# A change to a kernel

A Trainium2 kernel in Tile. Each change is traced through the code before it is run; then its result is given, and at the end why.

## The inputs

From the reference program:

~~~python
D_MODEL = 1024
BATCH = 1
SEQ = 256
DEPTH = 1
CONV_CH = 512
CONV_KERNEL = 31
ATTN_HEADS = 4
ATTN_HEAD_DIM = 64
ATTN_V_DIM = 2 * ATTN_HEAD_DIM
ATTN_WIDTH = ATTN_HEADS * ATTN_V_DIM
MIX_WIDTH = CONV_CH + ATTN_WIDTH
IN_COLS = 2 * CONV_CH + 3 * ATTN_WIDTH
N_EXPERTS = 32
TOP_K = 4
D_FF = D_MODEL
SWIGLU_LIMIT = 7.0
SWIGLU_ALPHA = 1.702
Q_BLOCK = 128
ROW_BLOCK = 256
N_MOD = 6
EPS = 1e-5
kernel_name = "hymba_conformer_diffattn_moe_adaln"
_drawn_inputs = setup_inputs
def setup_inputs(seed: int = 0) -> dict:
    key = jax.random.key(seed)
    ks = jax.random.split(key, 24)
    L, D, E = DEPTH, D_MODEL, N_EXPERTS
    n = lambda k, shape, s: jax.random.normal(k, shape, jnp.float32) * s
    return {
        "x": n(ks[0], (BATCH, SEQ, D), 1.0),
        "c": n(ks[1], (BATCH, D), 1.0),
        "w_ada": n(ks[2], (L, D, N_MOD * D), 0.5 * D ** -0.5),
        "b_ada": n(ks[3], (L, N_MOD * D), 0.02),
        "norm1_g": 1.0 + n(ks[4], (L, D), 0.02),
        "w_in": n(ks[5], (L, D, IN_COLS), D ** -0.5),
        "q_norm_g": 1.0 + n(ks[6], (L, ATTN_HEAD_DIM), 0.02),
        "k_norm_g": 1.0 + n(ks[7], (L, ATTN_HEAD_DIM), 0.02),
        "lambda_q1": n(ks[8], (L, ATTN_HEAD_DIM), 0.1),
        "lambda_k1": n(ks[9], (L, ATTN_HEAD_DIM), 0.1),
        "lambda_q2": n(ks[10], (L, ATTN_HEAD_DIM), 0.1),
        "lambda_k2": n(ks[11], (L, ATTN_HEAD_DIM), 0.1),
        "subln_g": 1.0 + n(ks[12], (L, ATTN_V_DIM), 0.02),
        "conv_w": n(ks[13], (L, CONV_KERNEL, CONV_CH), CONV_KERNEL ** -0.5),
        "conv_b": n(ks[14], (L, CONV_CH), 0.02),
        "conv_ln_g": 1.0 + n(ks[15], (L, CONV_CH), 0.02),
        "conv_ln_b": n(ks[16], (L, CONV_CH), 0.02),
        "w_out": n(ks[17], (L, MIX_WIDTH, D), MIX_WIDTH ** -0.5),
        "norm2_g": 1.0 + n(ks[18], (L, D), 0.02),
        "w_router": n(ks[19], (L, D, E), D ** -0.5),
        "b_router": n(ks[20], (L, E), 0.01),
        "w_gate_up": n(ks[21], (L, E, D, 2 * D_FF), D ** -0.5),
        "b_gate_up": n(ks[22], (L, E, 2 * D_FF), 0.02),
        "w_down": n(ks[23], (L, E, D_FF, D), D_FF ** -0.5),
        "b_down": n(jax.random.fold_in(key, 99), (L, E, D), 0.02),
    }
def setup_inputs(seed=0):
    import zlib
    import numpy as np
    out = dict(_drawn_inputs(seed))
    spreads = {}
    factors = {'norm1_g': 6.111,
     'q_norm_g': 8.0,
     'k_norm_g': 8.0,
     'lambda_q1': 3.524,
     'lambda_k1': 8.0,
     'lambda_q2': 8.0,
     'subln_g': 7.83,
     'conv_b': 8.0,
     'conv_ln_g': 8.0,
     'conv_ln_b': 8.0,
     'norm2_g': 3.878,
     'b_router': 4.593,
     'b_gate_up': 8.0,
     'b_down': 8.0}
    for name, (base, spread) in spreads.items():
        noise = np.random.default_rng([zlib.crc32(name.encode()), seed]).standard_normal(out[name].shape)
        drawn = base * np.exp(spread * noise) if base else spread * noise
        out[name] = __import__('jax').numpy.asarray(drawn.astype(out[name].dtype))
    for name, factor in factors.items():
        out[name] = (out[name] * factor).astype(out[name].dtype)
    return out
~~~

## The kernel

This version passes the check below. Parts that the changes do not touch are left out, as marked.

~~~python
import concourse.bass as bass
import concourse.tile as tile
from concourse import mybir
F32 = mybir.dt.float32
BF = mybir.dt.bfloat16
I32 = mybir.dt.int32
AF = mybir.ActivationFunctionType
OP = mybir.AluOpType
AX = mybir.AxisListType
ET = mybir.EngineType
PSUM = bass.MemoryType.PSUM
T = 256
NT = 2
KD = 8
NE = 32
EPS = 1e-5
LAM0 = 0.2
SLOPES = [2.0 ** (-2 * (h + 1)) for h in range(4)]
PC = {}
_n = 0
for _name, _w in (("c", 8), ("n1", 8), ("n2", 8), ("bada", 48), ("cw", 124), ("cb", 4), ("lg", 4), ("lb", 4),
                  ("qg", 1), ("kg", 1), ("sg", 1), ("lam", 256), ("br", 32), ("wr", 256)):
    PC[_name] = (_n, _n + _w)
    _n += _w
NPAR = _n
def hybrid_layer(tc, xT_d, par_d, ada_d, win_d, wout_d, bgu_d, bdn_d, wgu_d, wdn_d, out_d):
    nc = tc.nc
    V, A, G, TE = nc.vector, nc.scalar, nc.gpsimd, nc.tensor
    opened = []
    def pool(**kw):
        p = tc.tile_pool(reuse_waits="tile", **kw)
        r = p.__enter__()
        opened.append((r, p))
        return r
    def close(r):
# ... lines 36 to 42 stand in the diff
    nc.sync.dma_start(par, par_d)
    xT = cp.tile([128, KD, T], F32, name="xT")
    for i in range(2):
        nc.sync.dma_start(xT[:, 4 * i:4 * i + 4], xT_d[:, 4 * i:4 * i + 4])
    def pc(name, i=None, j=None):
        a, b = PC[name]
# ... lines 49 to 113 stand in the diff
        y = t.bitcast(F32)
        for i in range(3):
            V.tensor_tensor(u, y, y, OP.mult)
            between()
            V.scalar_tensor_tensor(u, u, -0.5, m, op0=OP.mult, op1=OP.mult)
            between()
            V.scalar_tensor_tensor(r if i == 2 else y, u, 1.5, y, op0=OP.add, op1=OP.mult)
            between()
        return r
    order = tc.manual_schedule(engines={ET.PE, ET.DVE, ET.Activation, ET.SP, ET.Pool})
    order.__enter__()
    zero = mid.tile([128, 512], BF, name="zero")
    V.memset(zero, 0.0)
    identf = cp.tile([128, 128], F32, name="identf")
    V.tensor_scalar(identf, dgrid, 0.0, None, op0=OP.is_equal)
# ... lines 129 to 134 stand in the diff
        TE.matmul(pcr[i % 2], zero[:, 0:128], zero, start=True, stop=True)
    cs = mid.tile([128, KD], F32, name="cs")
    A.activation(cs, pc("c"), AF.Sigmoid)
    V.tensor_mul(cs, cs, pc("c"))
    crow = cp.tile([128, 1024], F32, name="crow")
    for h in range(2):
# ... lines 141 to 146 stand in the diff
            w = ADA[s, q][:, i * 1024:i * 1024 + 1024]
            V.scalar_tensor_tensor(w, w, 1.0, crow, op0=OP.mult, op1=OP.mult,
                                   accum_out=modT[:, s, 2 * q + i:2 * q + i + 1])
        if 1 not in halves:
            return
        m = modT[:, s, 2 * q:2 * q + 2]
        V.tensor_add(m, m, pc("bada", 8 * s + 2 * q, 8 * s + 2 * q + 2))
# ... lines 154 to 173 stand in the diff
                A.activation(hT[:, k], hT[:, k], AF.Identity, scale=a1[:, k:k + 1], bias=modT[:, 0, k:k + 1])
# ... lines 175 to 284 stand in the diff
        if t == 0:
            SQ[w] = mid.tile([128, NT, 8], F32, name=f"sq{w}")
        sq = early.tile([128, 512], F32, name="sqq")
        A.activation(sq, PQ[w, t], AF.Square)
        V.tensor_reduce(SQ[w][:, t], sq.rearrange("p (g i) -> p g i", i=64), axis=AX.X, op=OP.add)
    def head_norm(w):
        r = rms_scale(SQ[w].rearrange("p a b -> p (a b)"), 64, 16, f"q{w}")
        for t in range(NT):
            qn = early.tile([128, 8, 64], F32, name="qn", bufs=2)
            V.tensor_mul(qn, PQ[w, t].rearrange("p (g i) -> p g i", i=64),
                         r[:, 8 * t:8 * t + 8, None].to_broadcast([128, 8, 64]))
            PQ[w, t] = qn
    def head_turn(w, t):
        qn = PQ[w, t]
        tp = ps_s.tile([128, 4, 128], F32, name="pt", bufs=2)
# ... lines 300 to 347 stand in the diff
    def head_out(i, **kw):
        sq = early.tile([128, 4, 128], F32, name="sqq")
        A.activation(sq, PO[i], AF.Square)
        ss = mid.tile([128, 4], F32, name="sso", bufs=2)
        V.tensor_reduce(ss, sq, axis=AX.X, op=OP.add)
        ro = rms_scale(ss, 128, 4, f"o{i}", **kw)
        V.tensor_mul(osb[:, 4 * i:4 * i + 4], PO[i], ro[:, :, None].to_broadcast([128, 4, 128]))
    def head_mix(h):
        pt = ps_s.tile([128, NT, 128], F32, name="pt", bufs=2)
        for t in range(NT):
# ... lines 358 to 447 stand in the diff
            o = (k % 2) * 1024 + d * 128
            TE.matmul(po4[d // 2][:, d % 2], WO[i][k // 2][:, o:o + 128], mixT[:, 4 * i + k],
                      start=first and k == 0 and d % 2 == 0, stop=last and k == 3, skip_group_check=True)
# ... lines 451 to 472 stand in the diff
    rv = rms_scale(vs, 1, NT, "c")
    for d in range(2, 5):
        out_proj(d, 1, (2, 3))
    rbc = ps_s.tile([128, T], F32, name="pt", bufs=2)
    for t in range(NT):
        TE.transpose(rbc[:, t * 128:t * 128 + 128], rv[:, t:t + 1].to_broadcast([128, 128]), identf)
# ... lines 479 to 503 stand in the diff
        counter[0] += 1
        return pl.tile([128, 2048], F32, name="w")
    def wchunk(src):
        t = wtile()
        nc.sync.dma_start(t, src)
# ... lines 509 to 516 stand in the diff
    G.memset(ones1, 1.0)
    def residual(d):
        V.scalar_tensor_tensor(x2[:, d], po4[d // 2][:, d % 2], modT[:, 2, d:d + 1], xT[:, d],
                               op0=OP.mult, op1=OP.add)
        S2[d] = late.tile([128, T], F32, name="s2", bufs=2)
        A.activation(S2[d] if d else s2all, x2[:, d], AF.Square)
        if 0 < d < 7:
            G.tensor_tensor(s2all, s2all, S2[d], OP.add)
    def route(d):
        for t in range(NT):
            ts = slice(t * 128, t * 128 + 128)
            TE.matmul(pl[:, t], x2[:, d, ts], wr[:, d], start=d == 0 and t == 0, stop=d == KD - 1,
                      skip_group_check=True)
    def squares(s2, first):
        for t in range(NT):
            TE.matmul(ss2[:, t:t + 1], s2[:, t * 128:t * 128 + 128], ones1, start=first and t == 0, stop=not first,
                      skip_group_check=True)
    def turn_x(t, q):
        px = ps_s.tile([128, 4, 128], F32, name="pt", bufs=2)
        for i in range(4):
# ... lines 537 to 550 stand in the diff
        if d in (6, 7):
            turn_x(d - 6, 0)
    squares(s2all, True)
    route(KD - 1)
    squares(S2[7], False)
    for t in range(NT):
        turn_x(t, 1)
    warm = ps_s.tile([128, 512], F32, name="pt", bufs=2)
    for i in range(8):
        TE.matmul(warm, zero[:, 0:128], zero, start=True, stop=True)
    r2 = rms_scale(ss2, 1024, NT, "2")
    L = cp.tile([128, NT, NE], F32, name="L")
    m8 = cp.tile([128, NT, 8], F32, name="m8")
    mk = cp.tile([128, NT, NE], F32, name="mk")
    eq = mid.tile([128, NT, NE], F32, name="eq")
    need = mid.tile([128, NT], F32, name="need")
    cum = mid.tile([128, NT, NE], F32, name="cum")
    ge = cp.tile([128, NT, NE], F32, name="ge")
    nmx = cp.tile([128, NT], F32, name="nmx")
    gs = cp.tile([128, NT], F32, name="gs")
    mkb = mid.tile([128, NT, NE], BF, name="mkb")
    for t in range(NT):
        V.scalar_tensor_tensor(L[:, t], pl[:, t], r2[:, t:t + 1], rbias, op0=OP.mult, op1=OP.add)
    for t in range(NT):
        V.max(m8[:, t], L[:, t])
    fourth = m8[:, :, 3:4].to_broadcast([128, NT, NE])
    V.tensor_tensor(eq, L, fourth, OP.is_equal)
    V.tensor_tensor(mk, L, fourth, OP.is_gt)
    V.tensor_reduce(need, mk, axis=AX.X, op=OP.add, negate=True)
    for t in range(NT):
        V.tensor_tensor_scan(cum[:, t], eq[:, t], eq[:, t], 0.0, op0=OP.add, op1=OP.max)
    V.tensor_scalar(need, need, 4.0, None, op0=OP.add)
    for t in range(NT):
        V.scalar_tensor_tensor(eq[:, t], cum[:, t], need[:, t:t + 1], eq[:, t], op0=OP.is_le, op1=OP.mult)
    V.tensor_add(mkb, mk, eq)
    pp = ps_s.tile([128, 3, NE], F32, name="pt", bufs=2)
    TE.matmul(pp[:, 0], before, mkb[:, 0], start=True, stop=True)
    TE.matmul(pp[:, 1], onesb, mkb[:, 0], start=True, stop=False)
    TE.matmul(pp[:, 1], before, mkb[:, 1], start=False, stop=True)
    TE.matmul(pp[:, 2], onesb, mkb[:, 0], start=True, stop=False)
    TE.matmul(pp[:, 2], onesb, mkb[:, 1], start=False, stop=True)
    warm = ps_s.tile([128, 512], F32, name="pt", bufs=2)
    for i in range(6):
        TE.matmul(warm, zero[:, 0:128], zero, start=True, stop=True)
    V.tensor_add(mk, mk, eq)
    pos = cp.tile([128, NT, NE], F32, name="pos")
# ... lines 597 to 603 stand in the diff
        if k % 2:
            A.activation(dst, src, AF.Identity, scale=a2[:, k:k + 1], bias=sh2[:, k:k + 1])
        else:
            V.tensor_scalar(dst, src, a2[:, k:k + 1], sh2[:, k:k + 1], op0=OP.mult, op1=OP.add)
    def hots(es, name, weight):
        hot = wk.tile([128, NT, 2, 64], F32, name=name)
        for t in range(NT):
            for i, e in enumerate(es):
                V.tensor_scalar(hot[:, t, i], iota[:, 0:64], pos[:, t, e:e + 1], weight(t, e),
                                op0=OP.is_equal, op1=OP.mult)
        return hot.rearrange("p a b c -> p a (b c)")
    def gate_hots(es):
        return hots(es, "hotg", lambda t, e: ge[:, t, e:e + 1])
    def prep_hot(p):
        PP[p] = hots((2 * p, 2 * p + 1), "hot", lambda t, e: r2[:, t:t + 1])
        XG[p] = wk.tile([128, KD, 128], F32, name="xg", bufs=2)
    def gather(p, q, tag="misc"):
        px = ps_e.tile([128, 4, 128], F32, name=tag)
        for i in range(4):
            k = 4 * q + i
            for t in range(NT):
                TE.matmul(px[:, i], xtok[:, t, k * 128:k * 128 + 128], PP[p][:, t], start=t == 0, stop=t == NT - 1)
        return px
    def gathered(p, q, px):
        for i in range(4):
            affine(XG[p][:, 4 * q + i], px[:, i], 4 * q + i)
    def prep_s(p, hot, tag="pg"):
        px = ps_e.tile([128, NT, 128], F32, name=tag)
        for t in range(NT):
            TE.transpose(px[:, t], hot[:, t], identf)
        S[p] = wk.tile([128, NT, 128], F32, name="s", bufs=2)
        A.activation(S[p], px, AF.Copy)
    def scatter(p):
        for d in range(KD):
            TE.matmul(Y[d // 2][:, d % 2], O[p][:, d * 128:d * 128 + 128], S[p].rearrange("p a b -> p (a b)"),
                      start=False, stop=False, skip_group_check=True)
    def scatter_one(d):
        TE.matmul(Y[d // 2][:, d % 2], O[NE // 2 - 1][0:64, d * 128:d * 128 + 128],
                  S[NE // 2 - 1].rearrange("p a b -> p (a b)")[0:64], start=False, stop=False, skip_group_check=True)
    def bias(e, g, tag=None):
        P = ps_e.tile([128, 512], F32, name=tag or ("pg", "pu")[g])
        for n in range(2):
            o = g * 1024 + n * 512
            TE.matmul(P[64 * n:64 * n + 64], ehot[:, e:e + 1].to_broadcast([96, 64]), b3[:, o:o + 512],
                      start=True, stop=False)
        return P
    def gate_up(P, xg, W, between=None):
        for k in range(KD):
            if between:
                between(k)
            for n in range(2):
                o = (k % 2) * 1024 + n * 512
                TE.matmul(P[64 * n:64 * n + 64], xg[:, k], W[k // 2][:, o:o + 512], start=False, stop=k == KD - 1)
        return P
    def act_g(P, sg=None):
        gp = wk.tile([128, 512], F32, name="gp")
        V.tensor_scalar(gp, P, 7.0, None, op0=OP.min)
        if sg is None:
            sg = wk.tile([128, 512], F32, name="sg")
        A.activation(sg, gp, AF.Sigmoid, scale=1.702)
        V.tensor_mul(sg, gp, sg)
        return sg
    def act_u(P, sg, out=None):
        y = wk.tile([128, 512], F32, name="gp")
        V.tensor_scalar(y, P, -7.0, 7.0, op0=OP.max, op1=OP.min)
        out = y if out is None else out
        V.scalar_tensor_tensor(out, y, 1.0, sg, op0=OP.add, op1=OP.mult)
        return out
    def turn(y, yT=None):
        px = ps_e.tile([128, 4, 128], F32, name="pu")
        for j in range(4):
            TE.transpose(px[:, j], y[:, j * 128:j * 128 + 128], identf)
        if yT is None:
            yT = wk.tile([128, 4, 128], F32, name="yT")
        A.activation(yT[:, 0:2], px[:, 0:2], AF.Copy)
        V.tensor_copy(yT[:, 2:4], px[:, 2:4])
        return yT
    def down_part(W, f, n):
        if W is LAST:
# ... lines 683 to 685 left out
    def down(yT, W):
        P = ps_e.tile([128, 512], F32, name="pd")
        for f in range(8):
            for n in range(2):
                half, j = divmod(f, 4)
# ... lines 691 to 693 left out
    def extra_hot(e, b):
        hot = wk.tile([128, NT, 64], F32, name="hx")
        for t in range(NT):
            V.tensor_scalar(hot[:, t], iota[:, 64 * b:64 * b + 64], pos[:, t, e:e + 1], r2[:, t:t + 1],
                            op0=OP.is_equal, op1=OP.mult)
        return hot
    def extra_gate(e, b, W, hot):
        xg = more2.rearrange("p (k s) -> p k s", k=KD)
        for q, tag in enumerate(("misc", "pd")):
# ... lines 703 to 710 left out
        for t in range(NT):
            V.tensor_scalar(hg[:, t], iota[:, None, 64 * b:64 * b + 64].to_broadcast([128, 2, 64]),
                            pos[:, t, e:e + 1], ge[:, t, e:e + 1], op0=OP.is_equal, op1=OP.mult)
        act_g(gate_up(bias(e, 0), xg, W), more3)
        px = ps_e.tile([128, NT, 128], F32, name="misc")
        for t in range(NT):
            TE.transpose(px[:, t], more1[:, t * 128:t * 128 + 128], identf)
        A.activation(more1.rearrange("p (a b) -> p a b", a=NT), px, AF.Copy)
    def extra_up(e, W):
        xg = more2.rearrange("p (k s) -> p k s", k=KD)
        act_u(gate_up(bias(e, 1, "pg"), xg, W), more3, more3)
    def extra_down(W):
        P = down(turn(more3, more2.rearrange("p (a b) -> p a b", a=4)), W)
        V.tensor_copy(more2[0:64], P[0:64])
        A.activation(more2[64:128], P[64:128], AF.Copy)
        for d in range(KD):
            hs = slice(d // 4 * 64, d // 4 * 64 + 64)
            TE.matmul(Y[d // 2][:, d % 2], more2[hs, (d % 4) * 128:(d % 4) * 128 + 128], more1[hs],
                      start=False, stop=False, skip_group_check=True)
# ... lines 730 to 737 left out
    def expert_weights(e, again=False):
# ... lines 739 to 741 left out
        for n in range(2):
            for g in range(2):
# ... lines 744 to 747 left out
                LAST.append(t)
        return gu, LAST
    close(late)
    close(ps_s)
    close(mid)
    wk = pool(name="work", bufs=1, side="left")
    ps_y = pool(name="ps_y", bufs=1, space=PSUM, side="left")
    ps_e = pool(name="ps_e", bufs=1, space=PSUM, side="right")
# ... lines 756 to 763 left out
    PG = bias(0, 0)
    V.tensor_reduce(counts[:, NE:NE + 1], counts[:, :NE], axis=AX.X, op=OP.max)
    V.tensor_scalar(counts[:, NE + 1:], counts[:, NE - 1:NE], 64.0, counts[:, NE:NE + 1], op0=OP.add, op1=OP.max)
    V.tensor_copy(cnt, counts)
    V.tensor_scalar(nmx, m8[:, :, 0], -1.0, None, op0=OP.mult)
    for t in range(NT):
        A.activation(ge[:, t], L[:, t], AF.Exp, bias=nmx[:, t:t + 1])
    V.tensor_mul(ge, ge, mk)
    V.tensor_reduce(gs, ge, axis=AX.X, op=OP.add)
    V.reciprocal(gs, gs)
    V.tensor_mul(ge, ge, gs[:, :, None].to_broadcast([128, NT, NE]))
# ... lines 775 to 777 left out
    def turn_gates(k):
        if k == 6:
            pgt = ps_e.tile([128, T], F32, name="pu")
            for t in range(NT):
                TE.transpose(pgt[0:32, t * 128:t * 128 + 128], ge[:, t], identf)
            V.tensor_copy(gT, pgt[0:32])
    for e in range(NE):
        p, i = divmod(e, 2)
        W, D = expert_weights(e)
        xg = XG[p][:, :, 64 * i:64 * i + 64]
        hx = extra_hot(e, 1)
        sg = act_g(gate_up(PG, xg, W[0:4], None if e else turn_gates))
# ... lines 790 to 814 left out
        if e == 0:
            for d in range(KD):
                TE.matmul(Y[d // 2][:, d % 2], bdn[:, d * 128:d * 128 + 128], gT, start=d % 2 == 0, stop=False,
                          skip_group_check=True)
        if last:
            break
        PG = bias(e + 1, 0)
# ... lines 822 to 859 left out
    with tc.If(late_n > 128):
        for j in range(4):
            TE.matmul(Y[j].rearrange("p a b -> p (a b)"), nil[:, 0:128], nil, start=True, stop=False,
                      skip_group_check=True)
# ... lines 864 to 866 left out
    with tc.If(most_n > 128):
        for e in range(NE):
            n = count(e, every)
            with tc.If(n > 128):
                W, D = expert_weights(e, True)
# ... lines 872 to 880 left out
def kernel(**inputs):
# ... lines 882 to 916 left out
    args = [nc.dram_tensor(k, v.shape, mybir.dt.from_np(v.dtype), kind="ExternalInput").ap()
            for k, v in arrays.items()]
    args.append(nc.dram_tensor("out_0_dram", (128, 8, 256), F32, kind="ExternalOutput").ap())
# ... lines 920 to 924 left out
~~~

## The check

Each version is built for the chip and then run in the instruction-level simulator with its race detector on. The run must end, and the outputs must be finite and agree with the reference within bounds. A version can fail by a data race, a semaphore race, a deadlock, NaN or inf, wrong values, a read of memory that it has not written, or a refusal by the build. The simulator fills memory that was never written with NaN and refuses most reads of bytes that still belong to an earlier tile. Tile gives a tile its slot at its first write; tiles of one tag take their slots in the order in which the code first writes them, while other ready work may be reordered; a deadlock over slots is found when the kernel is built. The race detector takes semaphore waits and drains, with what follows from them, as order. Queue order serves between TensorE's matmuls and transposes, except in the row-tile case below; on another engine it does not order a compute instruction's write after an earlier compute instruction's read, whatever the distance. It also counts as data races, when nothing orders them, two engines on one PSUM bank and 32-partition quadrant, reads included; two matmuls from different row tiles of one tiling mode into one bank and quadrant; and two Pool instructions in which different Q7 cores both read or both write the same 16 partitions, the cores being counted from each operand's start partition. A wait on an engine's compute instruction covers its earlier compute instructions. Most reads of SBUF or PSUM bytes last written under another tensor's name are refused, padding included.

## Change 1, to the kernel above

~~~diff
--- before.py
+++ after.py
@@ -36,7 +36,8 @@
         i = [j for j, (a, _) in enumerate(opened) if a is r][0]
         opened.pop(i)[1].__exit__(None, None, None)
     cp = pool(name="keep", bufs=1, side="left")
-    ringA = pool(name="ringA", bufs=12, side="left")
+    ringA = pool(name="ringA", bufs=8, side="left")
+    ringW = pool(name="ringW", bufs=4, side="left")
     mid = pool(name="mid", bufs=1, side="left")
     early = pool(name="early", bufs=1, side="right")
     par = mid.tile([128, NPAR], F32, name="par")
@@ -49,65 +50,53 @@
         if i is None:
             return par[:, a:b]
         return par[:, a + i:a + (i + 1 if j is None else j)]
-    def chunk(src):
-        t = ringA.tile([128, 2048], F32, name="w")
+    def chunk(src, pl=ringA):
+        t = pl.tile([128, 2048], F32, name="w")
         nc.sync.dma_start(t, src)
         return t
     ADA, WI, WO = {}, {}, {}
-    def mod_product(i):
-        w = ADA[5, i // 2][:, i % 2 * 1024:i % 2 * 1024 + 1024]
-        G.tensor_mul(w, w, crow)
-    def mod_sum(i):
-        w = ADA[5, i // 2][:, i % 2 * 1024:i % 2 * 1024 + 1024]
-        A.activation(w, w, AF.Copy, accum_out=modT[:, 5, i:i + 1])
     def load_ada(s, q):
         ADA[s, q] = chunk(ada_d[s, q])
     pad = early.tile([128, 4, T + 30], F32, name="pad")
     acc = early.tile([128, 4, T], F32, name="acc")
     mean512 = early.tile([128, 128], F32, name="mean512")
     lp = early.tile([128, 2, 64], F32, name="lp")
-    hT = early.tile([128, KD, T], F32, name="hT")
-    pre1 = early.tile([128, T], F32, name="prod", bufs=5)
-    rest = early.tile([128, T], F32, name="rest")
+    sq1 = early.tile([128, KD, T], F32, name="hT")
+    qT = early.tile([128, 4, T], F32, name="qT")
+    kT = early.tile([128, 4, T], F32, name="kT")
+    alibi = early.tile([128, 4, NT, T], BF, name="alibi")
+    bgu = early.tile([NE, 2048], F32, name="s8")
+    vt = early.tile([128, NT, 512], F32, name="vt")
     b3m = early.tile([NE, 2048], BF, name="osb")
     dist = early.tile([128, NT, T], F32, name="sqq")
-    vt = early.tile([128, NT, 512], F32, name="vt")
-    kT = early.tile([128, 4, T], F32, name="kT")
-    bgu = early.tile([NE, 2048], F32, name="s8")
-    sq1 = early.tile([128, KD, T], F32, name="qz")
-    alibi = early.tile([128, 4, NT, T], BF, name="alibi")
     for q in range(4):
         load_ada(1, q)
         load_ada(0, q)
         WI[0, q] = chunk(win_d[q])
         if q == 0:
             nc.sync.dma_start(bgu, bgu_d)
-    for w in range(3):
+    for w in range(2):
         for c in range(2):
             WI[1 + w, c] = chunk(win_d[4 + 2 * w + c])
-        if w < 2:
-            load_ada(4, 2 * w)
-            load_ada(4, 2 * w + 1)
-        if w == 1:
-            load_ada(3, 0)
-            load_ada(3, 1)
-    for s, q in [(3, 2), (3, 3)] + [(2, q) for q in range(4)]:
-        load_ada(s, q)
+    for q in range(4):
+        load_ada(4, q)
+    for c in range(2):
+        WI[3, c] = chunk(win_d[8 + c])
+    diags = [ringW.tile([128, 2048], F32, name="w") for i in range(2)]
+    for s in (3, 2, 5):
+        for q in range(4):
+            load_ada(s, q)
     for i in (1, 0):
-        WO[i] = [chunk(wout_d[i, c]) for c in range(2)]
-    for q in range(4):
-        load_ada(5, q)
+        WO[i] = [chunk(wout_d[i, c], ringW) for c in range(2)]
     dgrid = mid.tile([128, 128], I32, name="dgrid")
     G.iota(dgrid, pattern=[[1, 128]], base=0, channel_multiplier=-1)
     iota = cp.tile([128, T], F32, name="iota")
     G.iota(iota, pattern=[[1, T]], base=1, channel_multiplier=0, allow_small_or_imprecise_dtypes=True)
     G.iota(dist, pattern=[[-128, NT], [1, T]], base=0, channel_multiplier=-1,
            allow_small_or_imprecise_dtypes=True)
-    def rms_scale(ss, n, width, tag, pl=None, between=lambda: None, pre=None, **kw):
-        names = ["prod"] * 4 if pl else [x + tag for x in ("rm", "rr", "rsi", "rsu")]
-        m, r, t, u = [pre if i == 0 and pre is not None else (pl or (cp if tag == "2" and i == 1 else mid)).tile([128, width], I32 if i == 2 else F32,
-                                                                         name=x, **kw)
-                      for i, x in enumerate(names)]
+    def rms_scale(ss, n, width, tag, between=lambda: None):
+        m, r, t, u = [(cp if tag == "2" and i == 1 else mid).tile([128, width], I32 if i == 2 else F32, name=x + tag)
+                      for i, x in enumerate(("rm", "rr", "rsi", "rsu"))]
         V.tensor_scalar(m, ss, 1.0 / n, EPS, op0=OP.mult, op1=OP.add)
         between()
         V.tensor_scalar(t, m.bitcast(I32), -0.5, 1597463007.0, op0=OP.mult, op1=OP.add)
@@ -129,6 +118,10 @@
     V.memset(mean512, 1.0 / 512)
     V.memset(pad[:, :, 0:15], 0.0)
     V.memset(pad[:, :, 15 + T:], 0.0)
+    quad = mid.tile([128, 1], F32, name="quad")
+    V.memset(quad, 0.0)
+    for i in range(4):
+        V.memset(quad[32 * i:32 * i + 1], 1.0)
     ps_c = pool(name="ps_c", bufs=1, space=PSUM, side="right")
     pcr = [ps_c.tile([128, 512], F32, name=f"cr{i}") for i in range(2)]
     for i in range(8):
@@ -141,6 +134,8 @@
         for k in range(4):
             TE.transpose(pcr[h][:, k * 128:k * 128 + 128], cs[:, 4 * h + k:4 * h + k + 1].to_broadcast([128, 128]),
                          identf)
+    for h in range(2):
+        A.activation(crow[:, 512 * h:512 * h + 512], pcr[h], AF.Copy)
     modT = cp.tile([128, 6, KD], F32, name="modT")
     def mod(s, q, halves=(0, 1)):
         for i in halves:
@@ -154,20 +149,30 @@
     for q in range(4):
         part = slice(2 * q, 2 * q + 2)
         A.activation(sq1[:, part], xT[:, part], AF.Square)
-    for h in range(2):
-        A.activation(crow[:, 512 * h:512 * h + 512], pcr[h], AF.Copy)
-    ss1 = ps_c.tile([128, T], F32, name="rb")
+    ssr = ps_c.tile([128, T], F32, name="ss")
     for k in range(KD):
-        TE.matmul(ss1, mean512, sq1[:, k], start=k == 0, stop=k == KD - 1)
-    r1 = rms_scale(ss1, 2, T, "1", early, pre=pre1, bufs=5)
-    pcv = [ps_c.tile([128, 2, T], F32, name=f"cv{j}") for j in range(4)]
+        g = k % 4 * 32
+        TE.matmul(ssr[g:g + 32], mean512[:, 0:32], sq1[:, k], start=k < 4, stop=k > 3)
+    ssrow = mid.tile([128, T], F32, name="ssrow")
+    A.activation(ssrow, ssr, AF.Copy)
+    ss1 = ps_c.tile([128, NT], F32, name="ss")
+    for t in range(NT):
+        TE.matmul(ss1[:, t:t + 1], ssrow[:, t * 128:t * 128 + 128], quad, start=True, stop=True)
     a1 = mid.tile([128, KD], F32, name="a1")
     def scale1(q):
         ks = slice(2 * q, 2 * q + 2)
         V.scalar_tensor_tensor(a1[:, ks], modT[:, 1, ks], 1.0, pc("n1", 2 * q, 2 * q + 2), op0=OP.add, op1=OP.mult)
+    mod(1, 0)
+    scale1(0)
+    r1 = rms_scale(ss1, 2, NT, "1")
+    mod(0, 0)
+    rb = ps_c.tile([128, T], F32, name="rb")
+    for t in range(NT):
+        TE.transpose(rb[:, t * 128:t * 128 + 128], r1[:, t:t + 1].to_broadcast([128, 128]), identf)
+    hT = early.tile([128, KD, T], F32, name="hT")
     def norm_x(q):
         ks = slice(2 * q, 2 * q + 2)
-        G.tensor_mul(hT[:, ks], xT[:, ks], r1[:, None, :].to_broadcast([128, 2, T]))
+        V.tensor_mul(hT[:, ks], xT[:, ks], rb[:, None, :].to_broadcast([128, 2, T]))
     def make_h(q):
         for k in range(2 * q, 2 * q + 2):
             if k % 2:
@@ -175,110 +180,111 @@
             else:
                 V.tensor_scalar(hT[:, k], hT[:, k], a1[:, k:k + 1], modT[:, 0, k:k + 1],
                                 op0=OP.mult, op1=OP.add)
-    def conv_in(q, j, g):
-        for kk in range(2):
-            k = 2 * q + kk
-            o = kk * 1024 + g * 512 + j * 128
-            TE.matmul(pcv[j][:, g], WI[0, q][:, o:o + 128], hT[:, k], start=k == 0 and g == 0,
-                      stop=k == KD - 1, skip_group_check=True)
-    qz = early.tile([128, 2, 4, T], F32, name="qz")
-    norm_x(0)
-    norm_x(1)
-    G.memset(qz, 0.0)
-    norm_x(2)
-    norm_x(3)
-    CUT = 28
-    slow = [(2, i) for i in range(5)]
-    for i in range(31):
-        slow += [(3, i)] + [(2, i + 5)] * (i < 26)
-    slow += [(1, i) for i in range(CUT)]
-    fast = [(j, i) for i in range(31) for j in (1, 0) if j == 0 or i >= CUT]
-    def tap(j, i):
-        return pad[:, j, i:i + T], pc("cw", 31 * j + i)
-    def slow_taps(n):
-        for _ in range(min(n, len(slow))):
-            j, i = slow.pop(0)
-            x, w = tap(j, i)
+    pcv = [ps_c.tile([128, 2, T], F32, name=f"cv{j}") for j in range(4)]
+    def conv_in(q, j):
+        for g in range(2):
+            for kk in range(2):
+                k = 2 * q + kk
+                o = kk * 1024 + g * 512 + j * 128
+                TE.matmul(pcv[j][:, g], WI[0, q][:, o:o + 128], hT[:, k], start=k == 0 and g == 0,
+                          stop=k == KD - 1, skip_group_check=True)
+    JS = (2, 3, 1, 0)
+    todo = [(j, i) for j in JS[:3] for i in range(31)]
+    dtodo, ptodo = list(range(31)), list(range(31))
+    def taps(n):
+        for _ in range(min(n, len(todo))):
+            j, i = todo.pop(0)
+            x, w = pad[:, j, i:i + T], pc("cw", 31 * j + i)
             if i == 0:
-                A.activation(acc[:, j], x, AF.Identity, scale=w, bias=pc("cb", j))
+                V.tensor_scalar(acc[:, j], x, w, pc("cb", j), op0=OP.mult, op1=OP.add)
             else:
-                prod = early.tile([128, T], F32, name="prod", bufs=5)
-                A.activation(prod, x, AF.Copy, scale=w)
-                G.tensor_tensor(acc[:, j], acc[:, j], prod, OP.add)
-    def fast_taps(n):
-        for _ in range(min(n, len(fast))):
-            j, i = fast.pop(0)
-            x, w = tap(j, i)
-            if j == 0 and i == 0:
-                V.tensor_scalar(acc[:, 0], x, w, pc("cb", 0), op0=OP.mult, op1=OP.add)
-            elif i == CUT and j == 1:
-                V.tensor_scalar(rest, x, w, None, op0=OP.mult)
-            else:
-                a = acc[:, 0] if j == 0 else rest
-                V.scalar_tensor_tensor(a, x, w, a, op0=OP.mult, op1=OP.add)
+                V.scalar_tensor_tensor(acc[:, j], x, w, acc[:, j], op0=OP.mult, op1=OP.add)
+    def diag(i):
+        return diags[i // 16][:, i % 16 * 128:i % 16 * 128 + 128]
+    def make_diags(n):
+        for _ in range(min(n, len(dtodo))):
+            i = dtodo.pop(0)
+            A.activation(diag(i), identf, AF.Copy, scale=pc("cw", i))
+    CV = []
+    def pe_taps(n):
+        if not CV:
+            CV.append(ps_s.tile([128, T], F32, name="pc"))
+        for _ in range(min(n, len(ptodo))):
+            i = ptodo.pop(0)
+            TE.matmul(CV[0], diag(i), pad[:, 0, i:i + T], start=i == 0, stop=i == 30)
     tiny = mid.tile([128, 1], F32, name="tiny")
     def table(f):
         A.activation(tiny, identf[:, 0:1], f)
-    for q in range(4):
+    b3 = cp.tile([96, 2048], BF, name="b3")
+    identb = mid.tile([128, 128], BF, name="identb")
+    before = mid.tile([128, 128], BF, name="before")
+    onesb = mid.tile([128, 128], BF, name="onesb")
+    ehot = cp.tile([96, NE], BF, name="ehot")
+    eh = early.tile([96, 3, NE], F32, name="eh")
+    lam = mid.tile([128, 2], F32, name="lam")
+    gq8 = mid.tile([128, 1], F32, name="gq8")
+    sg8 = mid.tile([128, 1], F32, name="sg8")
+    norm_x(0)
+    make_h(0)
+    A.activation(b3[0:32], bgu, AF.Copy)
+    A.activation(dist, dist, AF.Abs)
+    V.tensor_sub(bgu, bgu, b3[0:32])
+    norm_x(1)
+    V.tensor_scalar(identb, dgrid, 0.0, None, op0=OP.is_equal)
+    V.tensor_scalar(before, dgrid, 0.0, None, op0=OP.is_gt)
+    V.memset(onesb, 1.0)
+    for j in JS:
+        conv_in(0, j)
+    mod(1, 1)
+    scale1(1)
+    mod(0, 1)
+    make_h(1)
+    A.activation(b3m, bgu, AF.Copy)
+    for h in range(2):
+        A.activation(alibi[:, h], dist, AF.Copy, scale=-SLOPES[h])
+    norm_x(2)
+    norm_x(3)
+    V.tensor_sub(bgu, bgu, b3m)
+    for j in JS:
+        conv_in(1, j)
+    for q in (2, 3):
         mod(1, q)
         scale1(q)
         mod(0, q)
         make_h(q)
-        if q == 3:
+        if q == 2:
+            A.activation(b3[32:64], b3m, AF.Copy)
+            A.activation(b3[64:96], bgu, AF.Copy)
+            for h in range(2, 4):
+                A.activation(alibi[:, h], dist, AF.Copy, scale=-SLOPES[h])
+            for i in range(3):
+                V.tensor_scalar(eh[:, i], dgrid[:96, :NE], -32.0 * i, None, op0=OP.is_equal)
+            V.tensor_add(eh[:, 0], eh[:, 0], eh[:, 1])
+            V.tensor_add(ehot, eh[:, 0], eh[:, 2])
+            for i in range(2):
+                V.tensor_mul(lp[:, i], pc("lam", 128 * i, 128 * i + 64), pc("lam", 128 * i + 64, 128 * i + 128))
+            V.tensor_reduce(lam, lp, axis=AX.X, op=OP.add)
+            make_diags(12)
+            V.tensor_scalar(gq8, pc("qg"), 0.125, None, op0=OP.mult)
+            V.tensor_scalar(sg8, pc("sg"), 1.0 - LAM0, None, op0=OP.mult)
+        else:
             table(AF.Sigmoid)
-        for j in (2, 3, 1, 0):
-            for g in range(2):
-                conv_in(q, j, g)
+        for j in JS:
+            conv_in(q, j)
             if q == 3:
                 sg = early.tile([128, T], F32, name="sg", bufs=3)
                 A.activation(sg, pcv[j][:, 1], AF.Sigmoid)
                 V.tensor_mul(pad[:, j, 15:15 + T], pcv[j][:, 0], sg)
-                slow_taps((5, 6, 0, 0)[(2, 3, 1, 0).index(j)])
-        if q == 0:
-            b3 = cp.tile([96, 2048], BF, name="b3")
-            A.activation(b3[0:32], bgu, AF.Copy)
-            G.tensor_tensor(bgu, bgu, b3[0:32], OP.subtract)
-            identb = mid.tile([128, 128], BF, name="identb")
-            V.tensor_scalar(identb, dgrid, 0.0, None, op0=OP.is_equal)
-            before = mid.tile([128, 128], BF, name="before")
-            V.tensor_scalar(before, dgrid, 0.0, None, op0=OP.is_gt)
-            onesb = mid.tile([128, 128], BF, name="onesb")
-            V.memset(onesb, 1.0)
-            A.activation(dist, dist, AF.Abs)
-            for h in range(2):
-                A.activation(alibi[:, h], dist, AF.Copy, scale=-SLOPES[h])
-        if q == 1:
-            A.activation(b3m, bgu, AF.Copy)
-            G.tensor_tensor(bgu, bgu, b3m, OP.subtract)
-            A.activation(b3[32:64], b3m, AF.Copy)
-            for h in range(2, 4):
-                A.activation(alibi[:, h], dist, AF.Copy, scale=-SLOPES[h])
-            ehot = cp.tile([96, NE], BF, name="ehot")
-            eh = early.tile([96, 3, NE], F32, name="eh")
-            for i in range(3):
-                V.tensor_scalar(eh[:, i], dgrid[:96, :NE], -32.0 * i, None, op0=OP.is_equal)
-            V.tensor_add(eh[:, 0], eh[:, 0], eh[:, 1])
-            V.tensor_add(ehot, eh[:, 0], eh[:, 2])
-            lam = mid.tile([128, 2], F32, name="lam")
-            for i in range(2):
-                V.tensor_mul(lp[:, i], pc("lam", 128 * i, 128 * i + 64), pc("lam", 128 * i + 64, 128 * i + 128))
-            V.tensor_reduce(lam, lp, axis=AX.X, op=OP.add)
-            gq8 = mid.tile([128, 1], F32, name="gq8")
-            V.tensor_scalar(gq8, pc("qg"), 0.125, None, op0=OP.mult)
-            sg8 = mid.tile([128, 1], F32, name="sg8")
-            V.tensor_scalar(sg8, pc("sg"), 1.0 - LAM0, None, op0=OP.mult)
-        if q == 2:
-            A.activation(b3[64:96], bgu, AF.Copy)
+                taps(4)
     close(ps_c)
     ps_s = pool(name="ps_s", bufs=1, space=PSUM, side="right")
     mixT = mid.tile([128, KD, T], F32, name="mixT")
     pall = early.tile([128, 8, T], F32, name="s8")
     osb = early.tile([128, 8, 128], F32, name="osb")
     PQ, SQ = {}, {}
-    def proj(w, t, ks=range(KD)):
-        if ks[0] == 0:
-            PQ[w, t] = ps_s.tile([128, 512], F32, name="pq", bufs=4)
-        for k in ks:
+    def proj(w, t):
+        PQ[w, t] = ps_s.tile([128, 512], F32, name="pq", bufs=4)
+        for k in range(KD):
             TE.matmul(PQ[w, t], hT[:, k, t * 128:t * 128 + 128],
                       WI[1 + w, k // 4][:, (k % 4) * 512:(k % 4) * 512 + 512], start=k == 0, stop=k == KD - 1)
     def head_squares(w, t):
@@ -300,48 +306,48 @@
         for h in range(4):
             TE.transpose(tp[:, h], qn[:, 2 * h:2 * h + 2].rearrange("p a b -> p (a b)"), identf)
         ts = slice(t * 128, t * 128 + 128)
-        if w == 0:
-            A.activation(qz[0:64, 0, :, ts], tp[0:64], AF.Copy, scale=gq8[0:64])
-            A.activation(qz[64:128, 1, :, ts], tp[64:128], AF.Copy, scale=gq8[64:128])
-        else:
-            A.activation(kT[:, :, ts], tp, AF.Copy, scale=pc("kg"))
+        A.activation((qT, kT)[w][:, :, ts], tp, AF.Copy, scale=(gq8, pc("kg"))[w])
     SC, SM = {}, {}
-    def scores(u):
-        h, t = divmod(u, 2)
-        SC[u] = sp = ps_s.tile([128, 2, T], F32, name="pq", bufs=4)
+    def scores(h):
+        SC[h] = sp = [ps_s.tile([128, NT, T], F32, name="pq", bufs=4) for c in range(2)]
+        for t in range(NT):
+            for c in range(2):
+                cs_ = slice(64 * c, 64 * c + 64)
+                TE.matmul(sp[c][:, t], qT[cs_, h, t * 128:t * 128 + 128], kT[cs_, h], start=t == 0, stop=False,
+                          skip_group_check=True)
         for c in range(2):
-            TE.matmul(sp[:, c], qz[:, c, h, t * 128:t * 128 + 128], kT[:, h], start=c == 0, stop=False,
-                      skip_group_check=True)
-        TE.matmul(sp, identb, alibi[:, h, t, None, :].to_broadcast([128, 2, T]), start=False, stop=True,
-                  skip_group_check=True)
-    def softmax(u):
-        sp = SC.pop(u)
-        nm = early.tile([128, 2], F32, name="nm", bufs=2)
-        V.tensor_reduce(nm, sp, axis=AX.X, op=OP.max, negate=True)
-        p1 = early.tile([128, T], F32, name="sg", bufs=3)
-        sm = early.tile([128, 2], F32, name="smx", bufs=3)
+            TE.matmul(sp[c], identb, alibi[:, h], start=False, stop=True, skip_group_check=True)
+    def softmax(h):
+        sp = SC.pop(h)
+        nm = early.tile([128, 2, NT], F32, name="nm", bufs=2)
         for c in range(2):
-            A.activation(pall[:, u] if c == 0 else p1, sp[:, c], AF.Exp, bias=nm[:, c:c + 1],
-                         accum_out=sm[:, c:c + 1])
-        SM[u] = p1, sm
-    def sums(u):
-        p1, sm = SM[u]
+            V.tensor_reduce(nm[:, c], sp[c], axis=AX.X, op=OP.max, negate=True)
+        p1 = early.tile([128, NT, T], F32, name="p1", bufs=2)
+        sm = early.tile([128, 2, NT], F32, name="smx", bufs=2)
+        for c in range(2):
+            for t in range(NT):
+                A.activation(p1[:, t] if c else pall[:, 2 * h + t], sp[c][:, t], AF.Exp, bias=nm[:, c, t:t + 1],
+                             accum_out=sm[:, c, t:t + 1])
+        SM[h] = p1, sm
+    def difference(h):
+        p1, sm = SM.pop(h)
         V.reciprocal(sm, sm)
-        V.tensor_mul(sm[:, 1:2], sm[:, 1:2], nlam)
-    def difference(u):
-        p1, sm = SM.pop(u)
-        V.tensor_scalar(pall[:, u], pall[:, u], sm[:, 0:1], None, op0=OP.mult)
-        V.scalar_tensor_tensor(pall[:, u], p1, sm[:, 1:2], pall[:, u], op0=OP.mult, op1=OP.add)
+        V.tensor_mul(sm[:, 1], sm[:, 1], nlam.to_broadcast([128, NT]))
+        for t in range(NT):
+            p0 = pall[:, 2 * h + t]
+            V.tensor_scalar(p0, p0, sm[:, 0, t:t + 1], None, op0=OP.mult)
+            V.scalar_tensor_tensor(p0, p1[:, t], sm[:, 1, t:t + 1], p0, op0=OP.mult, op1=OP.add)
     PO = {}
-    def turn_p(u):
-        pt = ps_s.tile([128, NT, 128], F32, name="pt", bufs=2)
-        for kt in range(NT):
-            TE.transpose(pt[:, kt], pall[:, u, kt * 128:kt * 128 + 128], identf)
-        A.activation(pall[:, u], pt.rearrange("p a b -> p (a b)"), AF.Copy)
+    def turn_p(h):
+        for u in (2 * h, 2 * h + 1):
+            pt = ps_s.tile([128, NT, 128], F32, name="pt", bufs=2)
+            for kt in range(NT):
+                TE.transpose(pt[:, kt], pall[:, u, kt * 128:kt * 128 + 128], identf)
+            A.activation(pall[:, u], pt.rearrange("p a b -> p (a b)"), AF.Copy)
     def attend(u):
         h = u // 2
         if u % 4 == 0:
-            PO[u // 4] = ps_s.tile([128, 4, 128], F32, name="po", bufs=2)
+            PO[u // 4] = ps_s.tile([128, 4, 128], F32, name="po")
         po = PO[u // 4][:, u % 4]
         for kt in range(NT):
             TE.matmul(po, pall[:, u, kt * 128:kt * 128 + 128], vt[:, kt, h * 128:h * 128 + 128], start=kt == 0, stop=kt == NT - 1)
@@ -358,90 +364,72 @@
             TE.transpose(pt[:, t], osb[:, 2 * h + t], identf)
         A.activation(mixT[:, 4 + h], pt.rearrange("p a b -> p (a b)"), AF.Copy, scale=sg8)
     proj(0, 0)
-    slow_taps(9)
-    fast_taps(16)
+    taps(12)
+    make_diags(8)
     head_squares(0, 0)
     proj(0, 1)
-    slow_taps(10)
+    taps(14)
+    make_diags(11)
+    head_squares(0, 1)
+    proj(1, 0)
+    head_norm(0)
     mod(4, 0)
-    mod(4, 1)
-    head_squares(0, 1)
-    head_norm(0)
-    proj(1, 0)
-    slow_taps(10)
-    mod(4, 2)
     head_squares(1, 0)
+    proj(1, 1)
+    for q in range(1, 4):
+        mod(4, q)
+    taps(4)
     head_turn(0, 0)
     head_turn(0, 1)
-    proj(1, 1)
-    slow_taps(9)
-    mod(4, 3)
-    mod(3, 0)
-    mod(3, 1, [0])
     head_squares(1, 1)
-    head_norm(1)
-    proj(2, 0)
     A.activation(lam, lam, AF.Exp)
     nlam = mid.tile([128, 1], F32, name="nlam")
     V.tensor_sub(nlam, lam[:, 1:2], lam[:, 0:1])
     V.tensor_scalar(nlam, nlam, -LAM0, None, op0=OP.add)
-    slow_taps(10)
-    mod(3, 1, [1])
-    mod(3, 2)
+    proj(2, 0)
+    head_norm(1)
+    mod(3, 0)
+    mod(3, 1)
     head_turn(1, 0)
     head_turn(1, 1)
     A.activation(vt[:, 0], PQ[2, 0], AF.Copy)
-    for u in range(8):
-        scores(u)
-        if u == 7:
-            proj(2, 1, [7])
-            A.activation(vt[:, 1], PQ[2, 1], AF.Copy)
-        softmax(u)
-        if u > 0:
-            sums(u - 1)
-        if u > 1:
-            difference(u - 2)
-        if u < 7:
-            proj(2, 1, [u])
-        if u > 2:
-            turn_p(u - 3)
-        slow_taps(3 if u < 3 else 2)
-        if u in (1, 3):
-            mod(3, 3, [u // 2])
-        elif u:
-            fast_taps(1)
-    sh2 = modT[:, 3]
-    rbias = mid.tile([128, NE], F32, name="rbias")
-    sb = ps_s.tile([128, NE], F32, name="po", bufs=2)
-    for k in range(KD):
-        TE.matmul(sb, sh2[:, k:k + 1].to_broadcast([128, 128]), pc("wr", 32 * k, 32 * k + 32),
-                  start=k == 0, stop=k == KD - 1)
+    scores(0)
+    proj(2, 1)
+    taps(8)
+    softmax(0)
+    A.activation(vt[:, 1], PQ[2, 1], AF.Copy)
+    scores(1)
+    taps(8)
+    difference(0)
+    pe_taps(8)
+    softmax(1)
+    turn_p(0)
+    taps(6)
+    difference(1)
+    scores(2)
+    pe_taps(8)
+    turn_p(1)
+    softmax(2)
     for u in range(4):
         attend(u)
-    sums(7)
-    difference(6)
-    turn_p(5)
-    difference(7)
-    V.tensor_add(rbias, sb, pc("br"))
-    turn_p(6)
+    taps(6)
+    difference(2)
+    scores(3)
+    pe_taps(8)
+    turn_p(2)
+    softmax(3)
     head_out(0)
-    slow_taps(2)
-    turn_p(7)
-    mod(2, 0, [0])
-    slow_taps(4)
+    difference(3)
+    pe_taps(7)
+    A.activation(acc[:, 0], CV[0], AF.Identity, bias=pc("cb", 0))
+    turn_p(3)
+    taps(93)
     for u in range(4, 8):
         attend(u)
-    head_out(1, between=lambda: fast_taps(1))
-    fast_taps(62)
-    warm = ps_s.tile([128, 512], F32, name="pq", bufs=4)
-    for i in range(10):
-        TE.matmul(warm, zero[:, 0:128], zero, start=True, stop=True)
     for h in range(2):
         head_mix(h)
-    slow_taps(93)
+    head_out(1)
     table(AF.Sigmoid)
-    for i in range(6):
-        mod_product(i)
     po4 = [ps_s.tile([128, 2, T], F32, name="pq", bufs=4) for i in range(4)]
     def out_proj(d, i, ks, first=False, last=False):
         for k in ks:
@@ -451,22 +439,22 @@
     a2 = cp.tile([128, KD], F32, name="a2")
     for d in range(KD):
         out_proj(d, 1, (0, 1), True)
-    V.tensor_add(acc[:, 1], acc[:, 1], rest)
-    mod(2, 0, [1])
-    mu = ps_s.tile([128, T], F32, name="po", bufs=2)
-    for j in (2, 3, 0, 1):
-        TE.matmul(mu, mean512, acc[:, j], start=j == 2, stop=j == 1)
+    mu = ps_s.tile([128, T], F32, name="pc")
+    for j in JS:
+        TE.matmul(mu, mean512, acc[:, j], start=j == JS[0], stop=j == JS[-1])
     for h in (2, 3):
         head_mix(h)
+    mod(3, 2)
     V.tensor_sub(acc, acc, mu[:, None, :].to_broadcast([128, 4, T]))
     sqc = early.tile([128, 4, T + 30], F32, name="pad")
     A.activation(sqc[:, :, :T], acc, AF.Square)
-    for i in range(4):
-        mod_sum(i)
-    mod(2, 1)
+    V.scalar_tensor_tensor(a2, modT[:, 4], 1.0, pc("n2"), op0=OP.add, op1=OP.mult)
+    wr = mid.tile([128, KD, NE], F32, name="wr")
+    V.tensor_mul(wr, pc("wr").rearrange("p (k e) -> p k e", e=NE), a2[:, :, None].to_broadcast([128, KD, NE]))
+    mod(2, 0)
     for d in range(2):
         out_proj(d, 1, (2, 3))
-    vs = ps_s.tile([128, 2], F32, name="po", bufs=2)
+    vs = ps_s.tile([128, 2], F32, name="po")
     for t in range(NT):
         for j in range(4):
             TE.matmul(vs[:, t:t + 1], sqc[:, j, t * 128:t * 128 + 128], mean512[:, 0:1], start=j == 0, stop=j == 3)
@@ -479,25 +467,24 @@
     for j in range(4):
         V.tensor_mul(acc[:, j], acc[:, j], rbc)
         A.activation(sqc[:, j, :T], acc[:, j], AF.Sigmoid, scale=pc("lg", j), bias=pc("lb", j))
-        if j % 2:
-            G.tensor_scalar(acc[:, j], acc[:, j], pc("lg", j), pc("lb", j), op0=OP.mult, op1=OP.add)
+        V.tensor_scalar(acc[:, j], acc[:, j], pc("lg", j), pc("lb", j), op0=OP.mult, op1=OP.add)
     for j in range(4):
-        if j % 2 == 0:
-            V.tensor_scalar(acc[:, j], acc[:, j], pc("lg", j), pc("lb", j), op0=OP.mult, op1=OP.add)
         V.tensor_mul(mixT[:, j], acc[:, j], sqc[:, j, :T])
-    mod_product(6)
-    mod_product(7)
-    mod_sum(4)
-    mod_sum(5)
     for d in range(5, KD):
         out_proj(d, 1, (2, 3))
-    V.scalar_tensor_tensor(a2, modT[:, 4], 1.0, pc("n2"), op0=OP.add, op1=OP.mult)
-    wr = mid.tile([128, KD, NE], F32, name="wr")
-    V.tensor_mul(wr, pc("wr").rearrange("p (k e) -> p k e", e=NE), a2[:, :, None].to_broadcast([128, KD, NE]))
+    mod(2, 1)
+    mod(3, 3)
+    sh2 = modT[:, 3]
+    rbias = mid.tile([128, NE], F32, name="rbias")
+    sb = ps_s.tile([128, NE], F32, name="pc")
+    for k in range(KD):
+        TE.matmul(sb, sh2[:, k:k + 1].to_broadcast([128, 128]), pc("wr", 32 * k, 32 * k + 32),
+                  start=k == 0, stop=k == KD - 1)
+    V.tensor_add(rbias, sb, pc("br"))
     close(early)
     ringB = pool(name="ringB", bufs=7, side="right")
     late = pool(name="late", bufs=1, side="right")
-    pattern = [ringB] * 7 + [ringA] * 12
+    pattern = [ringA] * 8 + [ringB] * 7 + [ringW] * 4
     counter = [0]
     def wtile():
         pl = pattern[(counter[0]) % len(pattern)]
@@ -509,8 +496,8 @@
         return t
     x2 = xT
     xtok = cp.tile([128, NT, 1024], F32, name="xtok")
-    ss2 = ps_s.tile([128, 2], F32, name="po", bufs=2)
-    pl = ps_s.tile([128, NT, NE], F32, name="po", bufs=2)
+    ss2 = ps_s.tile([128, 2], F32, name="po")
+    pl = ps_s.tile([128, NT, NE], F32, name="pc")
     S2 = {}
     s2all = late.tile([128, T], F32, name="s2all")
     ones1 = late.tile([128, 1], F32, name="ones1")
@@ -537,14 +524,12 @@
             TE.transpose(px[:, i], x2[:, 4 * q + i, t * 128:t * 128 + 128], identf)
         A.activation(xtok[:, t, q * 512:q * 512 + 512], px.rearrange("p a b -> p (a b)"), AF.Copy)
     before_d = None
-    MODS = {0: (2, 2), 2: (2, 3, [0]), 1: (2, 3, [1])}
-    for d in (0, 2, 1, 3, 4, 6, 5, 7):
+    MODS = {0: (2, 2), 1: (2, 3), 3: (5, 0), 4: (5, 1), 6: (5, 2), 5: (5, 3)}
+    for d in (0, 1, 2, 3, 4, 6, 5, 7):
         out_proj(d, 0, range(4), last=True)
         residual(d)
         if d in MODS:
             mod(*MODS[d])
-        if d in (3, 4):
-            mod_sum(d + 3)
         if before_d is not None:
             route(before_d)
         before_d = d
@@ -597,7 +582,6 @@
     V.scalar_tensor_tensor(pos, pp[:, 0:2], 1.0, mk, op0=OP.add, op1=OP.mult)
     counts = cp.tile([1, NE + 2], F32, name="counts")
     V.tensor_copy(counts[:, :NE], pp[0:1, 2])
-    V.tensor_add(modT[:, 5], modT[:, 5], pc("bada", 40, 48))
     cnt = cp.tile([1, NE + 2], I32, name="cnt")
     XG, S, O, PP = {}, {}, {}, {}
     def affine(dst, src, k):
~~~

### Trace

1. The hunks in order.
 - `ringA` goes from 12 to 8 buffers, and `ringW` with 4 buffers is new; both hold 8 KiB tiles of tag `w`.
 - `chunk` takes a pool. `mod_product` and `mod_sum` go. The early tiles are re-tagged (`sq1` on `hT`, new `qT`), and the load order changes. `diags` are two `ringW` tiles, and the four WO chunks move to `ringW`.
 - `rms_scale` is simplified, and `quad` is new.
 - The first norm goes through `ssr`, `ssrow`, `ss1` and `rb`.
 - The convolution is redone: channel block 0 on TensorE with `diags` into tag `pc`, the others on VectorE.
 - Scores use 64-row slices of `qT` and `kT`, with two banks per head.
 - `po` becomes one buffer. `mu`, `sb` and `pl` move to `pc`.
 - `mod(5, q)` moves to VectorE in the `MODS` table. The wtile `pattern` changes, and the late `bada` add goes.

2. `ringW` sizes: 8 + 4 = 12 tiles of 8 KiB, as before. In `early`, `qz`, `prod` and `rest` go, while `qT` (4 KiB) and `p1` (2 × 2 KiB) come. The net of these is not growth.

3. PSUM banks. `ps_c` holds cr0, cr1, ss, rb and cv0 to cv3, which is 8. `ps_s` holds pq 4, pt 2, po 1 and pc 1, which is 8. Both fit exactly.

4. First norm. `TE.matmul(ssr[g:g + 32], mean512[:, 0:32], sq1[:, k], start=k < 4, stop=k > 3)` gives k=0 and k=4 to quadrant 0, and k=3 and k=7 to quadrant 96. Does the start at k=1 wipe the bits of k=0? The Trainium skill's PSUM page puts the zero region at bank × written quadrants, so the four groups are independent. `quad` is 1.0 at partitions 0, 32, 64 and 96, so `ss1` is the square sum / 512, and `rms_scale(ss1, 2, NT, "1")` halves it to / 1024. `ss1` shares tag `ss` with `ssr`, whose only reader is the `ssrow` copy that `ss1` needs anyway. This closes.

5. Scores. For c=0 the rows are 0 to 63 into `sp[0]`; for c=1 they are 64 to 127 into `sp[1]`. Do two row tiles meet in one bank? `sp` is a list of two tiles of 2 × 256 fp32 = 2 KiB, one bank each, so they do not. The `identb` matmul uses the full array and follows in queue order. Only t=0 has `start`, and t=1 meets cleared bits in other columns. Closed by `SC[h] = sp = [... for c in range(2)]`.

6. Tag `pq`, 4 slots. The sequence is PQ00, PQ01, PQ10, PQ11, PQ20, sp0 (two), PQ21, sp1 (two). PQ20 needs PQ00 freed by `head_norm(0)`, written before `proj(2, 0)`. `sp0[1]` and PQ21 need `head_norm(1)`, also written before. `scores(1)` follows `softmax(0)` and both `vt` copies. No cycle arises. `p1` and `smx` have two buffers, and `difference(h)` precedes `softmax(h+2)`.

7. Tap counts. `make_diags` covers 12 + 8 + 11 = 31, `pe_taps` 8 + 8 + 8 + 7 = 31, and `taps(93)` drains the rest. `diag(i)` for i = 0 to 15 lies in `diags[0]`, and for 16 to 30 in `diags[1]`. Values and indices agree.

8. `ringW` slots. The tile() calls come in the order `diags = [ringW.tile([128, 2048], F32, name="w") for i in range(2)]`, then `WO[i] = [chunk(wout_d[i, c], ringW) for c in range(2)]` for i = 1, 0. That is six tiles on four slots of one tag. Which take the slots first? A tile gets its slot at its first write, and within a tag the order is that of the writes in the code. The diags call writes nothing. Each WO chunk is written at once by `nc.sync.dma_start(t, src)` inside `chunk`. The first write of `diags[0]` is `A.activation(diag(i), identf, AF.Copy, scale=pc("cw", i))`, reached through `make_diags(12)` in the q == 2 branch, far below.

9. So the tag order is WO[1][0], WO[1][1], WO[0][0], WO[0][1], diags[0], diags[1]. The first four fill slots 0 to 3, and `diags[0]` has to wait until a WO chunk is released.

10. When is the first WO chunk released? WO[1][0] is read by `out_proj(d, 1, (0, 1), True)` for all eight d, and the other three later. These TensorE instructions come after `head_mix(0)` and `head_mix(1)` and read `mixT[:, 4 + k]`, written by `A.activation(mixT[:, 4 + h], ...)` on ScalarE.

11. Could ScalarE get past the blocked diag write? `order = tc.manual_schedule(engines={ET.PE, ET.DVE, ET.Activation, ET.SP, ET.Pool})` is entered before `make_diags`, so ScalarE keeps the written order. Behind diag(0) stand the q=3 `table`, the sigmoids, `head_squares`, the `kT` and `qT` copies, the softmax exponentials and the `mixT` copies. The cycle is: diag(0) waits for the release of WO[1][0]; that release waits for `out_proj` on TensorE; `out_proj` waits for the `mixT` copies; they stand behind diag(0) on ScalarE. On TensorE, `pe_taps` also reads `diag(i)` before `out_proj`.

12. Could the WO loads be pushed behind the diags by a shortage of `ringA` slots? There are 12 + 4 + 4 + 2 + 12 = 34 `ringA` chunks before them in the code, on 8 slots. The 34th needs 26 releases, while 22 + 2 (`mod(3, 0)`, `mod(3, 1)`) = 24 occur before the first `out_proj`. If SP kept the written order, the WO loads would sit behind ADA[5, 2] and ADA[5, 3], which wait for `mod(3, 2)` and `mod(3, 3)`. Those follow work on VectorE that needs `out_proj` to have passed on TensorE: again a cycle. If the loads, written before the manual schedule, are reordered, they find `ringW` empty and take it at once. Neither reading lets the diags in first under the tag rule.

13. Remaining places. `mod(5, q)` adds `pc("bada", 40 + 2q, ...)` before `close(mid)`, so the removed add is covered. Tag `pc` runs CV, mu, sb, pl and tag `po` runs PO[0], PO[1], vs, ss2; each has its last read written before the next first write. `sq1` on tag `hT` is fully read by the `ssr` matmuls before `hT` is written. No fault is found there.

14. The arithmetic, banks and score tiles close. What does not close is tag `w` of `ringW`, where four WO loads written first hold all the slots that `diags` needs, and their release depends on work behind the diag writes. This follows from code order and not from timing. The forecast is a deadlock over slots, found when the kernel is built. The remaining doubt is whether the declared position of `diags` secures them slots, which the first-write rule denies.

Verdict before the run: it deadlocks (chance of passing: 9 in 100).

### Result

The version deadlocked.

~~~text
DeadlockException: Deadlock detected!
Tile w_126 (needed by I-127, InstDMACopy from kernel.py::55) is waiting for a slot of tag 'w' (without tag= or offset=, a tile's tag is its name) of pool 'ringA' (bufs=8); all of that tag's slots are held by w_110, w_112, w_114, w_116, w_118, w_120, w_122, w_124.
Tile w_132 (needed by I-351, InstActivation from kernel.py::207) is waiting for a slot of tag 'w' (without tag= or offset=, a tile's tag is its name) of pool 'ringW' (bufs=4); all of that tag's slots are held by w_158, w_160, w_162, w_164.
If the tiles on a line above must be live at the same time, raise bufs= for their tag or give some of them another tag.
  line 904, in kernel: with tile.TileContext(nc) as tc:
~~~

## Trying a fix

Steps 8 to 11 found it: I-351 is the first diag write, w_132 is diags[0], and w_158 to w_164 are the four WO chunks holding ringW. The ringA line (w_126) follows from it. The diags need first writes ahead of the WO loads.

~~~diff
--- before.py
+++ after.py
@@ -84,4 +84,6 @@
         WI[3, c] = chunk(win_d[8 + c])
     diags = [ringW.tile([128, 2048], F32, name="w") for i in range(2)]
+    for i in range(2):
+        G.memset(diags[i][:, 0:1], 0.0)
     for s in (3, 2, 5):
         for q in range(4):
~~~

The two memsets give both diag tiles slots before any WO load. WO[1] takes the other two, and WO[0] waits for the last pe_taps, which stands before every out_proj. ScalarE overwrites the cleared column before any read. No space is added. The risk is that waiting WO[0] loads hold back other SP loads; but WO loads already passed a waiting ringA load in the failed build. Chance of passing: 82 in 100.

The patched version passed the check.

The run confirms that giving both diags a first write ahead of the WO loads removes the deadlock; the patched version was not run on a chip. The patch cures the fault. It gives up the early load of WO[0] and adds two short Pool writes that the diag copies must follow. Only one of WO[0]'s two chunks has to wait for the last `pe_taps`: the second `pe_taps(8)` ends with `diag(15)`, the last read of `diags[0]`, and frees a slot for the other. No second place to mend shows in the printed code.

## Why change 1 failed

The rule is Tile's slot at first write, given with the check: `diags = [ringW.tile(...) for i in range(2)]` reserves nothing, while each `chunk` writes its tile at once. Before the change there was no `ringW` and no diag tile: the WO chunks lay in `ringA`, where each printed tile was first written by its own load, so none was declared early and written late on ScalarE.

On a chip. The build stops while the instructions are being ordered, so no program exists and nothing reaches a chip.

The trace in hindsight. Steps 8 to 11 decided it and hold.

Step 12 is false in "which wait for `mod(3, 2)` and `mod(3, 3)`". The 25th release is `mod(3, 2)`, but the 26th is `mod(2, 0)`, written before `mod(3, 3)`. Also false is "Those follow work on VectorE that needs `out_proj` to have passed": `mod(3, 2)` stands before the `V.tensor_sub` that reads `mu`, and of these two releases only `mod(2, 0)` follows it. The branch would still close through `mod(2, 0)`.

The failed build settles two doubts: declaring the diags first secured no slot, and the WO loads took theirs while an earlier `ringA` load was still waiting. The patched version shows that a first write at the place of the declaration is enough, with the WO and `ADA[5, q]` loads left where they stand.

To carry over. When a tag has more tiles than slots, rank its tiles by first write, not by declaration. Then check that each tile that must wait can get a slot from a holder whose release needs neither that tile's write nor work standing behind that write on an engine that keeps the written order.
